# A change to a kernel

A Trainium2 kernel in raw Bass. Each change is traced through the code before it is run; then its result is given, and at the end why.

## The inputs

From the reference program:

~~~python
D_MODEL = 2048
BATCH = 1
SEQ = 256
DEPTH = 1
DEC_BATCH = 8
DEC_SEQ = 8
PAST_LEN = 2048
PAGE_SIZE = 128
N_META = 16
MIX_WIDTH = D_MODEL
GLA_WIDTH = MIX_WIDTH // 2
GLA_HEADS = 4
GLA_DV = GLA_WIDTH // GLA_HEADS
GLA_DK = GLA_DV // 2
GLA_KEY_WIDTH = GLA_HEADS * GLA_DK
GLA_RANK = 16
GLA_GATE_NORM = 16.0
GLA_CHUNK = 64
S5_WIDTH = MIX_WIDTH - GLA_WIDTH
S5_GROUP = 16
S5_GROUPS = S5_WIDTH // S5_GROUP
S5_STATE = 64
N_GROUPS = 4
EXPERTS_PER_GROUP = 8
N_EXPERTS = N_GROUPS * EXPERTS_PER_GROUP
EXPERT_HIDDEN = D_MODEL // 4
TOP_K = 2
EXPERT_BLOCK = 128
EPS = 1e-6
IN_COLS = 2 * GLA_KEY_WIDTH + 2 * GLA_WIDTH + GLA_RANK + S5_WIDTH
kernel_name = 'hymba_gla_s5_hmoe_step'
~~~

## The kernel

This version passes the check below. Parts that the changes do not touch are left out, as marked.

~~~python
import math
from contextlib import ExitStack
import concourse.bass as bass
from concourse import mybir
F32 = mybir.dt.float32
I32 = mybir.dt.int32
U32 = mybir.dt.uint32
BF16 = mybir.dt.bfloat16
ALU = mybir.AluOpType
ACT = mybir.ActivationFunctionType
AX = mybir.AxisListType
D = 2048
KT = D // 128
N_META, SEQ, NSEQ, DSEQ = 16, 256, 8, 8
NPRE = N_META + SEQ
NS = NSEQ * DSEQ
T = NPRE + NS
TO = SEQ + NS
# ... lines 19 to 27 left out
CL = 32
# ... lines 29 to 32 left out
SPC = CL // DSEQ
NG, EPG, NE, HID = 4, 8, 32, 512
CAP = 32
EPR = 4
SLOTS = EPR * CAP
NA = 2 * TO
NOVF = (NA - 1) // (CAP + 1)
NROUND = NE // EPR
# ... lines 41 to 74 left out
    def sync(self):
        if self.n:
            self.eng.wait_ge(self.sem, self.n)
class Region:
    def __init__(self, arena, start, size):
        self.arena, self.at, self.end = arena, start, start + size
    def take(self, *shape, parts=128):
        n = int(math.prod(shape))
        a = self.arena[0:parts, self.at:self.at + n]
        self.at += n
        assert self.at <= self.end, (self.at, self.end)
        if len(shape) == 1:
            return a
        names = "abcd"[:len(shape)]
        return a.rearrange(f"p ({' '.join(names)}) -> p {' '.join(names)}", **dict(zip(names[1:], shape[1:])))
# ... lines 90 to 94 left out
def build(nc, A):
    ctx = ExitStack()
    with ctx:
        def sem(name):
            return ctx.enter_context(nc.semaphore(name))
        arena = ctx.enter_context(nc.sbuf_tensor("arena", [128, ARENA], F32))
        ps = ctx.enter_context(nc.psum_tensor("ps", [128, 8, 512], F32))
# ... lines 102 to 122 left out
        rT = ra.take(8, TO)
# ... lines 124 to 129 left out
        glu_t = [Region(arena, ra.at - 384, 384).take(TO), Region(arena, at_g - T, T).take(TO)]
        xr = arena[0:XT_ROWS, at_v:at_v + 3 * D].rearrange("p (t d) -> p t d", t=3)
# ... lines 132 to 146 left out
        Psel = r.take(3, SLOTS)
        slot = r.take(SLOTS)
        destf = r.take(3, 2)
        toki = r.take(3).bitcast(I32)
        rowid = r.take(1).bitcast(I32)
        fold, slotL = r.take(128), r.take(128)
        Psel2 = Region(arena, r.at, 384).take(3, SLOTS)
        hsel, gfinX = r.take(512), r.take(512)
        xrow0 = Region(arena, at_c + D, D).take(D)
# ... lines 156 to 162 stand in the diff
        GUs = r.take(HID)
        Hs = r.take(4, CAP)
        HT = r.take(4, CAP)
        xrow = r.take(D)
        diag = Region(arena, r.at - D, D).take(3, 4, 128)
        rt = Region(arena, at_b + SIZE_B - 1024, 1024)
        mixT = Region(arena, at_c, SIZE_C).take(16, TO)
        r = Region(arena, at_c, SIZE_C)
        Os = r.take(D)
        slotB, ewtB = r.take(2, TO), r.take(2, TO)
        Wh, Wsel = r.take(2, TO), r.take(TO)
        row_scale, tok = r.take(128), r.take(3, 2)
        r = Region(arena, at_c, 8 * TO)
# ... lines 176 to 179 left out
        r = Region(arena, at_c + 8 * TO, 8 * TO)
# ... lines 181 to 185 left out
        r = Region(arena, at_c + 8 * TO, 512)
# ... lines 187 to 194 left out
        zT = r.take(8, TO)
        at_S = r.at
        S = r.take(H, DV)
# ... lines 198 to 213 left out
        hrow = Region(arena, at_d, 6144).take(3, D)
        hn = Region(arena, at_d + 6144, 6144).take(3, D)
# ... lines 216 to 229 left out
        at_x2 = r.at
        Hp = [r.take(2, 4, NCK + 1) for _ in range(2)]
        dec = [r.take(4, NCK) for _ in range(2)]
        KT_ = r.take(128)
        r = Region(arena, at_x2, 2688)
        Kexp = r.take(SPC, 128)
        Vn = [r.take(DV) for _ in range(2)]
        gT = gmix
# ... lines 238 to 243 stand in the diff
        r = Region(arena, at_x + 128, 128)
        br, ssp, hss = r.take(NL), r.take(3, 8), r.take(8)
        hT = [Region(arena, at_x2 + 2 * TO * b, 2 * TO).take(2, TO) for b in range(2)]
        r = rt
        ewt = r.take(3, 2)
        slotp = r.take(1)
        slotpi = r.take(1).bitcast(I32)
        ovexp = r.take(EPR * NOP).bitcast(I32)
# ... lines 252 to 256 left out
        sloti = r.take(SLOTS).bitcast(I32)
        r = Region(arena, at_b + D + 2 * TO, KT * SLOTS - 2 * TO)
# ... lines 259 to 269 left out
        logT = Region(arena, at_b + D, 2 * TO).take(2, TO, parts=NL)
        r = Region(arena, at_b + D + KT * SLOTS, HID + 4 * CAP + 4 * CAP)
        ovcmp = r.take(EPR * NOP, NE)
        ovf = r.take(EPR * NOP)
        hjunk = Region(arena, at_x2 + 4 * TO, 256).take(256)
# ... lines 275 to 357 left out
        piece_loaded = [sem(f"piece_loaded{i}") for i in range(12)]
# ... lines 359 to 370 left out
        out_a, out_b = sem("out_a"), sem("out_b")
        diag_ready = sem("diag_ready")
        spread_done = sem("spread_done")
        wstep, whalf, wsel_ready = sem("wstep"), sem("whalf"), sem("wsel_ready")
        sc_done = sem("sc_done")
        sc_added = sem("sc_added")
# ... lines 377 to 384 left out
        gains_spread, gfin_ready = sem("gains_spread"), sem("gfin_ready")
# ... lines 386 to 399 left out
        TR = [128, 128, 64]
# ... lines 401 to 419 left out
        def _(sp):
# ... lines 421 to 489 left out
            def expert_weights(e, first, pieces, fine=False):
                step = 1 if fine else 2
                for j in pieces[::step]:
# ... lines 493 to 501 left out
                    sp.dma_start(arena[:, 2048 * j:2048 * (j + step)],
                                 src[bass.ds(e, 1), :, 2048 * at:2048 * (at + step)].rearrange("e p n -> (e p) n"))\
                        .then_inc(piece_loaded[j], 16)
# ... lines 505 to 509 left out
            def store_rows(c):
                cols = slice(256 * c, 256 * c + 256)
# ... lines 512 to 514 left out
                sp.dma_start(hn_rows[SEQ:TO, cols], hrow[0:NS, 2, cols]).then_inc(hn_stored, 16)
            for i in range(2, 8):
# ... lines 517 to 522 left out
                if i == 6:
# ... lines 524 to 526 left out
                    sp.wait_ge(piece_loaded[8], 16)
                    sp.wait_ge(piece_loaded[10], 16)
                    down = A["w_down"][0, 1].rearrange("(p k) n -> p (k n)", k=4)
                    sp.dma_start(arena[:, at_d + 6144:at_d + 6144 + 4096], down[:, 0:4096]).then_inc(piece_loaded[8], 16)
                    sp.dma_start(next_down[2], down[:, 4096:6144]).then_inc(piece_loaded[10], 16)
# ... lines 532 to 535 left out
            sp.dma_start(next_down[3], A["w_down"][0, 1].rearrange("(p k) n -> p (k n)", k=4)[:, 6144:8192])\
                .then_inc(piece_loaded[11], 16)
            sp.wait_ge(piece_loaded[2], 16)
            sp.dma_start(next_first[1], A["w_up"][0, 1].rearrange("(p k) n -> p (k n)", k=KT)[:, 0:2048])\
                .then_inc(piece_loaded[2], 16)
            sp.wait_ge(logits_done, 1)
            sp.wait_ge(h_ss, 24)
            sp.wait_ge(piece_loaded[0], 16)
            sp.dma_start(next_first[0], A["w_gate"][0, 1].rearrange("(p k) n -> p (k n)", k=KT)[:, 0:2048])\
                .then_inc(piece_loaded[0], 16)
            expert_weights(1, 1, [1, 3, 4, 6, 5, 7], True)
            sp.wait_ge(piece_loaded[0], 32)
            sp.wait_ge(piece_loaded[2], 32)
# ... lines 549 to 551 left out
            sp.wait_ge(piece_loaded[8], 32)
            sp.wait_ge(piece_loaded[10], 32)
            expert_weights(2, 1, [8, 9, 10, 11])
            with sp.Fori(3, NE - EPR) as e:
# ... lines 556 to 558 left out
            with sp.If(n_over > 0):
                with sp.Fori(0, NOP) as o:
                    for i in range(EPR):
                        e = sp.value_load(ovexp[0:1, bass.ds(EPR * o + i, 1)], min_val=0, max_val=NE - 1)
                        expert_weights(e, EPR * o + (NE - EPR + i), range(12))
                sp.nop()
            for i in range(EPR):
# ... lines 566 to 571 stand in the diff
            sp.wait_ge(y_scattered, 32)
        @block.gpsimd
        def _(pool):
            gp = nc.gpsimd
            st = Steps(pool, pool_steps)
            def keep(ap, pattern, base, mult, count=masks_made):
# ... lines 578 to 773 left out
            st(gp.iota(sloti, pattern=[[1, SLOTS]], base=0, channel_multiplier=0))
# ... lines 775 to 784 left out
            st(gp.tensor_copy(slotp, slotpi))
# ... lines 786 to 788 left out
            for x in range(2):
                st(gp.tensor_tensor(fold2[:, x], ident[:, 2 * CAP * x:2 * CAP * x + CAP],
                                    ident[:, 2 * CAP * x + CAP:2 * CAP * x + 2 * CAP], ALU.add))
            st(gp.tensor_copy(slotL.rearrange("p (x s) -> p x s", x=4), bc(sloti[:, SLOTS - CAP:SLOTS].unsqueeze(1), 1, 4)))
            st(gp.tensor_scalar(slotq, slotp, float(SLOTS * (NROUND - 1)), None, ALU.add))
            st(gp.tensor_tensor(x4h, hmask, iota32[:, 0:EPR], ALU.mult))
            st.sync()
            st(gp.tensor_scalar(slotL, slotL, float(SLOTS * (NROUND - 1)), None, ALU.add))
            st(gp.tensor_tensor(fold.rearrange("p (x s) -> p x s", x=4), bc(fold2[:, 0:1], 1, 4), bc(fold2[:, 1:2], 1, 4),
                                ALU.add))
# ... lines 799 to 804 stand in the diff
            pool.wait_ge(h_ss, 24)
            pool.wait_ge(gains_loaded, 3 * 16)
            for x in range(4):
                pool.dma_start(gfinX[CAP * x:CAP * x + CAP], A["g_final"][512 * x:512 * x + 512]
                               .rearrange("(a d) -> a d", a=1).broadcast_to([CAP, 512])).then_inc(gains_loaded, 16)
# ... lines 810 to 812 left out
            pool.indirect_dma_start(out=xrow0, out_offset=None, in_=hn_rows,
                                    in_offset=bass.IndirectOffsetOnAxis(ap=rowid, axis=0),
                                    bounds_check=TO - 1, oob_is_err=False).then_inc(rows_loaded, 16)
            pool.wait_ge(spread_done, 2)
            gp.memset(xrow, 0.0).then_inc(xrow_cleared, 1)
            pool.wait_ge(xrow_cleared, 2)
            for m in range(1, NROUND):
# ... lines 820 to 822 left out
                pool.indirect_dma_start(out=xrow, out_offset=None, in_=hn_rows,
                                        in_offset=bass.IndirectOffsetOnAxis(ap=rowid, axis=0),
                                        bounds_check=TO - 1, oob_is_err=False).then_inc(rows_loaded, 16)
# ... lines 826 to 835 left out
        def _(act):
# ... lines 837 to 848 left out
            sc.activation(prm[:, LR:LDT + 1, :], ps[:, 4, 0:3 * NJ].rearrange("p (a j) -> p a j", a=3), ACT.Copy)\
# ... lines 850 to 853 left out
            def square(t):
# ... lines 855 to 857 left out
                ejunk = arena[0:XT_ROWS, D * (t % 2):D * (t % 2) + D]
# ... lines 859 to 868 left out
            sc.activation(MAG4, pr(X), ACT.Exp, scale=float(LC)).then_inc(trig_ready, 1)
            sc.activation(pr(SI), pr(R_), ACT.Sin).then_inc(trig_ready, 1)
            sc.activation(pr(CO), pr(CARG), ACT.Sin).then_inc(trig_ready, 1)
            def copy_states():
                act.wait_ge(prm_turned, 2)
                sc.activation(dR, ps[:, 4, 5 * NJ:6 * NJ], ACT.Copy).then_inc(vec_ready, 1)
                sc.activation(vecs, ps[:, 4, 3 * NJ:3 * NJ + 20], ACT.Copy).then_inc(vec_ready, 1)
                sc.activation(gT2, ps[:, 4, 3 * NJ + 20:3 * NJ + 36], ACT.Copy).then_inc(vec_ready, 1)
                act.wait_ge(xn_turned, 12)
                sc.activation(h0.rearrange("p r b j -> p (r b j)"), ps[:, 7, :], ACT.Copy).then_inc(h0_ready, 1)
            def copy_c():
                for i in range(4):
                    act.wait_ge(pad_turned, i + 1)
                    out = CT[:, i // 2, 4 * (i % 2):4 * (i % 2) + 4, :].rearrange("p c x -> p (c x)")
                    sc.activation(out, ps[:, CB[i], :], ACT.Copy).then_inc(ct_ready, 1)
# ... lines 884 to 890 left out
            def decay(c):
# ... lines 892 to 896 left out
                for q in range(4):
                    j = 4 * c + q
                    sc.activation(dec[c % 2][:, q], s5mask, ACT.Copy, scale=MAG4[:, j:j + 1]).then_inc(dec_ready, 1)
            def keep_last(c):
# ... lines 901 to 907 left out
                for r_ in range(2):
                    sc.activation(hp[:, r_, :, NPC:NCK:DSEQ // LC],
                                  h0[:, r_, :, 4 * c:4 * c + 4].rearrange("p s q -> p q s"), ACT.Copy).then_inc(hl_saved, 1)
# ... lines 911 to 917 left out
            def evacuate(p):
# ... lines 919 to 928 left out
                elif kind == "a":
                    act.wait_ge(xn_turned, 12)
                    sc.activation(aT, src, ACT.Copy).then_inc(proj_read, 1)
# ... lines 932 to 952 left out
                elif kind == "r":
                    sc.activation(rT[:, i, :], src[:, 0:TO], ACT.Silu).then_inc(proj_read, 1)
                else:
                    if i >= 2:
                        act.wait_ge(mix_s5, i - 1)
                    sc.activation(glu_t[i % 2], src[:, 0:TO], ACT.Sigmoid, bias=bglu[:, i:i + 1]).then_inc(proj_read, 1)
# ... lines 959 to 975 left out
            def copy_v(c):
# ... lines 977 to 979 left out
                sc.activation(Vn[c % 2], ps[:, 4, 0:DV], ACT.Copy).then_inc(v_copied, 1)
            def read_o(c):
                if c >= 1:
                    act.wait_ge(o_done, c)
                    st(sc.activation(junk, ps[:, 6, 0:DV], ACT.Square, accum_out=gss[:, c - 1:c]))
                    sc.activation(o_all[:, c - 1, :], ps[:, 6, 0:DV], ACT.Copy).then_inc(o_read, 1)
            def scale_o(chunks):
                for c in chunks:
                    sc.activation(o_all[:, c, :], o_all[:, c, :], ACT.Copy, scale=gss[:, 16 + c:17 + c]).then_inc(o_scaled, 1)
# ... lines 989 to 1025 left out
            for i in range(2):
                act.wait_ge(hl_turned, i + 1)
                sc.activation(hlT[:, 3 * i:3 * i + 3, :], ps[:, 2 + i, 0:384].rearrange("p (a b) -> p a b", b=128),
                              ACT.Copy).then_inc(hl_copied, 1)
            load_table(ACT.Sqrt)
            act.wait_ge(stores, 6 * 16)
            for i in range(8):
                for t in range(3):
# ... lines 1034 to 1036 left out
                    sc.activation(hjunk[0:TR[t]], hrow[0:TR[t], t, 256 * i:256 * i + 256], ACT.Square,
                                  accum_out=ssp[0:TR[t], t, i:i + 1]).then_inc(h_ss, 1)
                for k in range(2):
                    act.wait_ge(hn_turned, 2 * i + k + 1)
                    sc.activation(hT[i % 2][:, k, :], ps[:, 2 + k, 0:TO], ACT.Copy).then_inc(hnT_ready, 1)
            act.wait_ge(logits_done, 1)
            sc.activation(logT[:, 1], ps[64:64 + NL, 7, 0:TO], ACT.Copy).then_inc(logitsT_ready, 1)
            act.wait_ge(h_rstd, 1)
            sc.activation(hss[:, 0:3], hss[:, 0:3], ACT.Sqrt).then_inc(h_rstd, 1)
            def scale_h(t):
                sc.activation(hn[0:TR[t], t, :], hrow[0:TR[t], t, :], ACT.Copy, scale=tok[0:TR[t], t, 1:2])\
                  .then_inc(hn_ready, 1)
            load_table(ACT.Exp)
            for i in range(2):
# ... lines 1051 to 1057 stand in the diff
                act.wait_ge(gu_turned, n + 1)
                sc.activation(Hs, gate_up(i)[:, :, 0, :], ACT.Silu).then_inc(silu_ready, 1)
                if last:
                    return
                first = isinstance(m, int) and m == 0
# ... lines 1063 to 1068 stand in the diff
                    for x in range(2):
                        sc.activation(Os[CAP * i_:CAP * i_ + CAP, 512 * x:512 * x + 512],
                                      ps[CAP * x:CAP * x + CAP, 6 + i_ % 2, :], ACT.Copy).then_inc(out_a, 1)
            def copy_gains(quarters):
                for x in quarters:
                    act.wait_ge(gains_spread, x + 1)
                    sc.activation(gfin[:, 512 * x:512 * x + 512], ps[:, 2 + x % 2, :], ACT.Copy).then_inc(gfin_ready, 1)
            load_table(ACT.Silu)
            expert(0, 0, 0)
            expert(0, 1, None)
# ... lines 1079 to 1081 left out
            expert(0, 2, None)
            expert(0, 3, 1)
            with act.Fori(1, NROUND - 1) as m:
                expert(m, 0, None)
                expert(m, 1, None)
                expert(m, 2, None)
                expert(m, 3, m + 1)
            n_over = act.value_load(novf[0:1, 0:1], min_val=0, max_val=NOP)
            with act.If(n_over > 0):
                with act.Fori(0, NOP) as o:
                    expert(o + (NROUND - 1), 0, o + (NROUND - 1))
                    for i in range(1, EPR):
                        expert(o + (NROUND - 1), i, None)
                act.nop()
            def token_root(t):
                act.wait_ge(last_added, 2 * (t + 1))
                sc.activation(hn[0:TR[t], t, :], hrow[0:TR[t], t, :], ACT.Square, accum_out=ssum[0:TR[t], 8 + t:9 + t])\
                  .then_inc(fin_rstd[t], 1)
                act.wait_ge(fin_ss[t], 1)
# ... lines 1101 to 1110 stand in the diff
            load_table(ACT.Silu)
            act.wait_ge(hsel_done, 1)
            sc.activation(hsel, ps[:, 6, :], ACT.Copy).then_inc(hsel_copied, 1)
# ... lines 1114 to 1120 stand in the diff
        @block.vector
        def _(dve):
            ve = nc.vector
            st = Steps(dve, dve_steps)
            def mean(t):
                v = xss[0:XT_ROWS, t:t + 1]
                dve.wait_ge(xn_sq, t + 1)
                ve.tensor_scalar(v, v, 1.0 / D, EPS, ALU.mult, ALU.add).then_inc(xn_rstd, 1)
# ... lines 1129 to 1180 left out
            for r_ in range(2):
# ... lines 1182 to 1186 left out
                for g2 in range(2):
                    half = slice(64 * g2, 64 * g2 + 64)
                    st(ve.tensor_tensor(padv[half, :, g2, :], ta[half], tc[half], ALU.subtract if r_ == 0 else ALU.add))
            def powers_b(c):
                js = slice(4 * c, 4 * c + 4)
# ... lines 1192 to 1224 left out
            def copy_kernel(c):
                dve.wait_ge(pad_turned, 4 + 2 * c + 1)
                ve.tensor_copy(KT_, ps[:, YB[c % 2], TO:TO + 128]).then_inc(bu_read, 1)
# ... lines 1228 to 1371 left out
            def add_states(c, which=None):
                sample = c >= NCP
                for s_ in which or range(SPC if sample else 1):
                    dve.wait_ge(st_done, st_count(c) + (4 * (s_ // 2) + 3 + s_ % 2 if sample else 2))
                    for h_ in range(H):
                        b_, at = state_bank(c, s_, h_)
# ... lines 1378 to 1437 left out
            ve.tensor_scalar(hss[:, 0:3], hss[:, 0:3], 1.0 / D, EPS, ALU.mult, ALU.add).then_inc(h_rstd, 1)
            dve.wait_ge(logitsT_ready, 1)
            ve.tensor_tensor(logT[:, 0], logT[:, 1], ps[0:NL, 7, 0:TO], ALU.add).then_inc(logitsT_ready, 1)
# ... lines 1441 to 1487 left out
            st(ve.tensor_scalar(u2[2], u2[0], CAP - 0.5, None, ALU.is_ge))
            st(ve.scalar_tensor_tensor(out=u2[3], in0=eid, scalar=float(CAP), in1=u2[0], op0=ALU.mult, op1=ALU.add))
            st.sync()
            st(ve.scalar_tensor_tensor(out=u2[4], in0=u2[2], scalar=float(NO_ROW), in1=u2[3], op0=ALU.mult, op1=ALU.add))
            st.sync()
            for t in range(3):
                ve.tensor_scalar(Psel2[:, t], slot, u2[4][:, t, 0:1], None, ALU.is_equal).then_inc(p_half, 1)
            for t in range(3):
                dve.wait_ge(p_half, t + 1)
                ve.scalar_tensor_tensor(out=Psel[:, t], in0=slot, scalar=u2[4][:, t, 1:2], in1=Psel2[:, t],
                                        op0=ALU.is_equal, op1=ALU.add).then_inc(p_ready, 1)
            st(ve.tensor_copy(cnt, ps[:, 4, 3 * NE:4 * NE]))
            st.sync()
            st(ve.tensor_scalar(t32[0], cnt, 1.0, 1.0 / CAP, ALU.max, ALU.mult))
            st.sync()
            st(ve.tensor_scalar(t32[1], t32[0], -(CAP + 1) / (2.0 * CAP), MAGIC, ALU.add, ALU.add))
# ... lines 1504 to 1515 left out
            ve.tensor_scalar(rowid, ps[:, 1, 0:1], -1.0, float(NO_ROW), ALU.mult, ALU.add).then_inc(row_known, 1)
# ... lines 1517 to 1528 left out
            st(ve.tensor_scalar(u2[1], u2[1], float(NE - 1), float(CAP), ALU.add, ALU.mult))
# ... lines 1530 to 1536 left out
            st(ve.tensor_tensor(ovcmp[0:1], bc(ovc[0:1, :].unsqueeze(1), 1, EPR * NOP),
                                bc(iota32[0:1, 0:EPR * NOP].unsqueeze(2), 2, NE), ALU.is_le))
            st.sync()
            st(ve.tensor_reduce(ovf[0:1], ovcmp[0:1], AX.X, ALU.add))
            st(ve.tensor_scalar(ov[0:1, 0:1], ovc[0:1, NE - 1:NE], 0.0, float(NOP), ALU.is_gt, ALU.mult))
            st.sync()
            st(ve.tensor_scalar(ovf[0:1], ovf[0:1], float(NE - 1), None, ALU.min))
# ... lines 1544 to 1548 left out
            def to_diagonals():
                for t in range(3):
                    for k in range(4):
                        src = (destf, ewt)[k // 2][0:TR[t], t, k % 2:k % 2 + 1]
                        ve.tensor_scalar(diag[0:TR[t], t, k, 0:TR[t]], ident[0:TR[t], 0:TR[t]], src, None, ALU.mult)\
                            .then_inc(diag_ready, 1)
            def spread_copies():
                for i, dst in enumerate((slotB, ewtB)):
                    dve.wait_ge(spread_done, i + 1)
                    ve.tensor_copy(dst, ps[:, 4 + 2 * i:6 + 2 * i, 0:TO]).then_inc(spread_copied, 1)
            def way_back(m, column=slotp):
                if isinstance(m, int) and m == 0:
                    dve.wait_ge(spread_copied, 2)
                elif column is not slotp:
                    dve.wait_ge(wsel_ready, m)
                    dve.wait_ge(sc_done, 6 * m)
                else:
                    dve.wait_ge(whalf, m)
                    ve.tensor_scalar(slotp, slotp, float(SLOTS), None, ALU.add).then_inc(wstep, 1)
                    dve.wait_ge(wstep, m)
                    dve.wait_ge(wsel_ready, m)
                    dve.wait_ge(sc_done, 6 * m)
                ve.scalar_tensor_tensor(out=Wh, in0=slotB, scalar=column, in1=ewtB, op0=ALU.is_equal, op1=ALU.mult)\
# ... lines 1572 to 1585 stand in the diff
                    x_parts(inputs, xT if first else xT2)
                    if sel is not None and not start:
                        select(sel)
# ... lines 1589 to 1594 stand in the diff
                    select(sel)
                elif ahead is not None and not late:
                    name_row(ahead)
                if i and inputs is not None:
                    x_parts(inputs)
                dve.wait_ge(silu_ready, n + 1)
                ve.tensor_tensor(HT, Hs, gate_up(i)[:, :, 1, :], ALU.mult)\
                    .then_inc(hid_ready, 1)
                if back:
                    add_part(m - 1, 5)
                if late:
                    to_diagonals()
                elif back:
                    way_back(m, column)
                elif sel is not None and not start:
                    select(sel)
# ... lines 1611 to 1616 stand in the diff
                    for x in range(2, 4):
                        ve.tensor_copy(Os[CAP * i_:CAP * i_ + CAP, 512 * x:512 * x + 512],
                                       ps[CAP * x:CAP * x + CAP, 6 + i_ % 2, :]).then_inc(out_b, 1)
                if late:
                    spread_copies()
                    name_row(ahead)
                    way_back(m, column)
            def name_row(m):
                dve.wait_ge(rows_named, m + 1)
                ve.tensor_scalar(row_scale, ident, ps[:, 3, 1:2], None, ALU.mult)
                ve.tensor_scalar(rowid, ps[:, 3, 0:1], -1.0, float(NO_ROW), ALU.mult, ALU.add).then_inc(row_known, 1)
# ... lines 1628 to 1630 left out
            def x_parts(m, to=xT):
# ... lines 1632 to 1636 left out
                for i in range(4):
# ... lines 1638 to 1640 left out
                    ve.tensor_tensor(to[:, 4 * i:4 * i + 4], ps[:, 2 + i % 2, :].rearrange("p (k t) -> p k t", k=4),
                                     bc(gT[:, 4 * i:4 * i + 4].unsqueeze(2), 2, SLOTS), ALU.mult)\
                      .then_inc((xT_a, xT_b)[i % 2], 1)
            def select(m):
                dve.wait_ge(p_ready, 3 * m)
                ve.tensor_scalar(slot, slot, float(SLOTS), None, ALU.add).then_inc(p_step, 1)
                dve.wait_ge(p_step, m)
                for t in range(3):
                    ve.tensor_scalar(Psel[:, t], slot, destf[:, t, 0:1], None, ALU.is_equal).then_inc(p_half, 1)
                dve.wait_ge(p_half, 3 * m + 3)
                for t in range(3):
                    ve.scalar_tensor_tensor(out=Psel[:, t], in0=slot, scalar=destf[:, t, 1:2], in1=Psel[:, t],
                                            op0=ALU.is_equal, op1=ALU.add).then_inc(p_ready, 1)
            expert(0, 0, 0, None, 1)
            expert(0, 1, None, 1)
            expert(0, 2, None)
            expert(0, 3, 1, None, 2)
            dve.wait_ge(hn_ready, 3)
            with dve.Fori(1, NROUND - 1) as m:
                expert(m, 0, None, m + 1)
                expert(m, 1, None)
                expert(m, 2, None)
                expert(m, 3, m + 1, None, m + 2)
            dve.wait_ge(whalf, NROUND - 1)
            st(ve.tensor_scalar(slotp, slotp, float(SLOTS), None, ALU.add))
            st.sync()
            n_over = dve.value_load(novf[0:1, 0:1], min_val=0, max_val=NOP)
            with dve.If(n_over > 0):
                with dve.Fori(0, NOP) as o:
                    expert(o + (NROUND - 1), 0, o + NROUND, None, o + (NROUND + 1))
                    for i in range(1, EPR):
                        expert(o + (NROUND - 1), i, None)
                dve.nop()
            def last_norm(t):
                rr = slice(0, TR[t])
                x_ = ssum[rr, 8 + t:9 + t]
                dve.wait_ge(fin_rstd[t], 1)
                ve.tensor_scalar(x_, x_, 1.0 / D, EPS, ALU.mult, ALU.add).then_inc(fin_ss[t], 1)
                dve.wait_ge(fin_rstd[t], 2)
                ve.reciprocal(ssum[rr, 12 + t:13 + t], x_).then_inc(fin_ss[t], 1)
                dve.wait_ge(fin_ss[t], 2)
                ve.scalar_tensor_tensor(out=hn[rr, t, :], in0=hrow[rr, t, :], scalar=ssum[rr, 12 + t:13 + t],
                                        in1=gfin[rr], op0=ALU.mult, op1=ALU.mult).then_inc(fin_ready, 1)
            m_last = n_over + (NROUND - 1)
            dve.wait_ge(rconst, 2)
# ... lines 1686 to 1691 stand in the diff
                ve.tensor_scalar(Psel[:, t], slotL, destf[:, t, 0:1], None, ALU.is_equal).then_inc(p_half, 1)
            dve.wait_ge(p_half, 3 * (m_last + 3))
# ... lines 1694 to 1710 stand in the diff
            dve.wait_ge(rowf_ready, 1)
            ve.tensor_tensor(rowf, rowf, xcol, ALU.add).then_inc(rowf_ready, 1)
            dve.wait_ge(rowf_ready, 2)
            ve.tensor_copy(row_p, rowf).then_inc(rows_ready, 1)
            ve.tensor_scalar(rowc, rowf, 4.0 * SEQ, 4.0 * NO_ROW, ALU.is_lt, ALU.mult).then_inc(rowf_ready, 1)
# ... lines 1716 to 1723 left out
            ve.tensor_tensor(HT, Hs, gate_up(EPR - 1)[:, :, 1, :], ALU.mult)\
# ... lines 1725 to 1731 left out
            ve.tensor_scalar(ssq[:, 1:2], ps[:, 1, 2:3], 1.0 / D, EPS, ALU.mult, ALU.add).then_inc(yq_root, 1)
            dve.wait_ge(yq_root, 2)
            ve.reciprocal(ssq[:, 2:3], ssq[:, 1:2]).then_inc(yq_root, 1)
# ... lines 1735 to 1737 left out
            ve.scalar_tensor_tensor(out=yq, in0=yq, scalar=ssq[:, 2:3], in1=gfinX, op0=ALU.mult, op1=ALU.mult)\
                .then_inc(yq_final, 1)
        @block.tensor
        def _(pe):
# ... lines 1742 to 1748 left out
            def repeat_turns(count):
                for k in range(count):
                    te.transpose(ps[:, 7, 0:XT_ROWS], xr[:, 1, k % KT:D:KT], ident[0:XT_ROWS, 0:XT_ROWS])
            for n in range(12):
# ... lines 1753 to 1756 left out
                for k in range(4):
                    mm = te.transpose(ps[:, XB[n % 4], XT_ROWS * k:XT_ROWS * k + XT_ROWS],
                                      xr[:, t, 4 * g + k:D:KT], ident[0:XT_ROWS, 0:XT_ROWS])
# ... lines 1760 to 1801 left out
            def s5_in(c):
# ... lines 1803 to 1805 left out
                te.transpose(ps[:, YB[c % 2], TO:TO + 128], KT_, ident).then_inc(pad_turned, 1)
# ... lines 1807 to 1846 left out
            def gla_back(c):
# ... lines 1848 to 1858 left out
                if c:
                    te.matmul(ps[:, 6, 0:DV], PTm[c % 2], Vn[c % 2], start=True, stop=False, skip_group_check=True)
                    for s_ in range(SPC if sample else 1):
                        for h_ in range(H):
                            rows = slice(CL * h_, CL * h_ + CL)
                            lhs = qexp[:, h_, s_, :] if sample else qT[:, c, h_, :]
                            rhs = sstate[c - NCP][:, s_, h_] if sample else S[:, h_]
                            last = s_ == (SPC if sample else 1) - 1
# ... lines 1867 to 1873 left out
            def states(c, s_, heads):
                for h_ in heads:
                    rows = slice(CL * h_, CL * h_ + CL)
                    b_, at = state_bank(c, s_, h_)
# ... lines 1878 to 1983 left out
            for i in range(8):
# ... lines 1985 to 1987 left out
                for t in range(3):
# ... lines 1989 to 1992 left out
                    for m in range(16):
# ... lines 1994 to 1996 left out
                        else:
                            for x in range(2):
                                mm = te.matmul(ps[NS * x:NS * x + NS, OB[i % 2][t], 0:128], mixT[:, m, SEQ:TO],
# ... lines 2000 to 2013 left out
            for t in range(3):
                mm = te.transpose(ps[0:TR[t], 4, NL * t:NL * t + NL], logT[:, 0, 128 * t:128 * t + TR[t]], ident[0:NL, 0:NL])
# ... lines 2016 to 2018 left out
            for t in range(4):
                for t2 in range(min(t + 1, 3)):
                    mm = te.matmul(ps[:, 4, NE * t:NE * t + NE], (tri16 if t2 == t else ones16)[0:TR[t2]], M01[0:TR[t2], t2, :],
# ... lines 2022 to 2024 left out
            def gather(m):
# ... lines 2026 to 2029 left out
                for i in range(4):
# ... lines 2031 to 2034 left out
                    for k in range(4):
                        for t in range(3):
                            mm = te.matmul(ps[:, 2 + i % 2, SLOTS * k:SLOTS * (k + 1)], hn[0:TR[t], t, 4 * i + k:D:KT],
                                           Psel[0:TR[t], t, :], start=(t == 0), stop=(t == 2))
                    mm.then_inc(x_turned, 1)
            def name_first_rows():
                for t in range(3):
                    pe.wait_ge(p_ready, t + 1)
                    mm = te.matmul(ps[:, 1, 0:2], Psel[0:TR[t], t, :], tok[0:TR[t], t, :], start=(t == 0), stop=(t == 2))
# ... lines 2044 to 2046 left out
            def name_rows(m):
                pe.wait_ge(p_ready, 3 * (m + 1))
                for t in range(3):
                    mm = te.matmul(ps[:, 3, 0:2], Psel[0:TR[t], t, :], tok[0:TR[t], t, :], start=(t == 0), stop=(t == 2))
                mm.then_inc(rows_named, 1)
            def turn_rows(m, quarters=range(4)):
# ... lines 2053 to 2055 left out
                for i in quarters:
# ... lines 2057 to 2062 left out
                    for k in range(4):
                        out = ps[:, 2 + i % 2, SLOTS * k:SLOTS * (k + 1)]
                        if first:
                            mm = te.transpose(out, xrow0[:, 4 * i + k:D:KT], ident)
                        else:
                            mm = te.matmul(out, xrow[:, 4 * i + k:D:KT], row_scale, start=True, stop=True)
                    mm.then_inc(x_turned, 1)
            def spread():
                pe.wait_ge(diag_ready, 12)
                for k in range(4):
                    if k >= 2:
                        pe.wait_ge(out_a, 2 * k - 2)
                        pe.wait_ge(out_b, 2 * k - 2)
                    for t in range(3):
                        mm = te.matmul(ps[:, 4 + k, 128 * t:128 * t + TR[t]], ones[0:TR[t], :],
# ... lines 2078 to 2101 stand in the diff
                for t in range(3):
                    te.matmul(ps[:, 1, 0:1], Psel[0:TR[t], t, :], tok[0:TR[t], t, 0:1], start=(t == 0), stop=(t == 2))
                pe.wait_ge(wrow_ready, 1)
                pe.wait_ge(rconst, 2)
                te.matmul(ps[:, 1, 1:2], fold[SLOTS - CAP:SLOTS, :], wrow[SLOTS - CAP:SLOTS], start=True, stop=True)\
                  .then_inc(rows_named, 1)
                pe.wait_ge(last_added, 6)
                for t in range(3):
                    for x in range(4):
                        mm = te.matmul(ps[CAP * x:CAP * x + CAP, 6, :], Psel[0:TR[t], t, CAP * x:CAP * x + CAP],
                                       hrow[0:TR[t], t, 512 * x:512 * x + 512], start=(t == 0), stop=(t == 2))
                mm.then_inc(hsel_done, 1)
            def spread_gains(quarters):
                pe.wait_ge(gains_loaded, 7 * 16)
                for x in quarters:
                    if x >= 2:
                        pe.wait_ge(gfin_ready, x - 1)
                    te.matmul(ps[:, 2 + x % 2, :], ones[CAP * x:CAP * x + 1, :], gfinX[CAP * x:CAP * x + 1, :],
                              start=True, stop=True).then_inc(gains_spread, 1)
            def expert(m, i, inputs, ahead=None, turned=None, over=False, ending=False):
                n, first = EPR * m + i, isinstance(m, int) and m == 0
                rows, xt = m if turned is None else turned, xT2 if over else xT
# ... lines 2124 to 2126 left out
                last = ending and i == EPR - 1
                if start:
                    name_first_rows()
                    turn_rows(0, range(2))
                else:
                    if over and i == 0:
# ... lines 2133 to 2146 stand in the diff
                        pe.wait_ge(piece_loaded[2 * q + 2], 16 * (n + 1))
                    elif last or late or (first and i == 2 and q == 1):
                        loads = (3 if q == 1 else 2) if last else n
# ... lines 2150 to 2155 stand in the diff
                                           (next_first[up] if late and q == 0 else wpiece[4 * (q // 2) + 2 * up + q % 2])
                                           [:, HID * at:HID * at + HID],
                                           start=(q == 0 and k == 0), stop=(q == 3 and k == 1))
                        if k == 1:
# ... lines 2160 to 2171 stand in the diff
                    turn_rows(inputs)
                if ahead is not None and not late:
                    name_rows(ahead)
                pe.wait_ge(gu_copied, n + 1)
                if start:
                    pe.wait_ge(rconst, 2)
                for k in range(4):
                    at = 256 * (i % 2) + 2 * CAP * k
                    mm = te.matmul(ps[:, 1, at:at + 2 * CAP], GUs[:, k:HID:4], fold2.rearrange("p x t -> p (x t)"),
                                   start=True, stop=True)
                mm.then_inc(gu_turned, 1)
                if back:
                    add_back(m - 1, 5)
# ... lines 2185 to 2187 left out
                if not first or i >= 2:
                    pe.wait_ge(out_a, 2 * (n - 1))
                    pe.wait_ge(out_b, 2 * (n - 1))
                for k in range(4):
                    if k % 2 == 0:
                        pe.wait_ge(piece_loaded[8 + k], 16 * (n + 1))
                    elif last or (late and k == 3):
                        pe.wait_ge(piece_loaded[8 + k], 32 if last and k == 3 else 16)
                    for x in range(4):
                        mm = te.matmul(ps[CAP * x:CAP * x + CAP, 6 + i % 2, :], HT[:, k, :],
# ... lines 2198 to 2200 left out
                if late:
                    spread()
                    name_rows(ahead)
            expert(0, 0, 0)
            expert(0, 1, None, 1)
            expert(0, 2, None)
            expert(0, 3, 1)
            with pe.Fori(1, NROUND - 1) as m:
                expert(m, 0, None, m + 1)
                expert(m, 1, None)
                expert(m, 2, None)
                expert(m, 3, m + 1)
            pe.wait_ge(small_done, 1)
            n_over = pe.value_load(novf[0:1, 0:1], min_val=0, max_val=NOP)
            with pe.If(n_over > 0):
                with pe.Fori(0, NOP) as o:
                    for i in range(EPR):
                        expert(o + (NROUND - 1), i, None, None, o + NROUND, True)
                pe.nop()
            for i in range(EPR):
                expert(n_over + (NROUND - 1), i, None, None, NROUND - 1, False, True)
            pe.wait_ge(yq_ss, 1)
            te.matmul(ps[:, 1, 2:3], fold, ssq[:, 0:1], start=True, stop=True).then_inc(yq_folded, 1)
# ... lines 2224 to 2229 left out
def kernel(**inputs):
# ... lines 2231 to 2236 left out
    for name in _INS:
        a = _np.ascontiguousarray(inputs[name])
# ... lines 2239 to 2245 left out
~~~

## The check

Each version is built for the chip and then run in the instruction-level simulator with its race detector on. The run must end, and the outputs must be finite and agree with the reference within bounds. A version can fail by a data race, a semaphore race, a deadlock, NaN or inf, wrong values, a read of memory that it has not written, or a refusal by the build. The simulator fills memory that was never written with NaN and refuses most reads of bytes that still belong to an earlier tile.

## Change 1, to the kernel above

~~~diff
--- before.py
+++ after.py
@@ -156,7 +156,7 @@
         yq = Region(arena, at_c + D, 512).take(512)
         xcol, wrow, wq, rowf, rowc = r.take(1), r.take(1), r.take(1), r.take(1), r.take(1)
         row_p, row_s = r.take(1).bitcast(I32), r.take(1).bitcast(I32)
-        ssq, slotq = r.take(4), r.take(1)
+        ssq, slotq, slot3 = r.take(4), r.take(1), r.take(1)
         fold2, x4h = r.take(2, CAP), r.take(EPR)
         r = Region(arena, at_b + D, SIZE_B - D)
         xT = r.take(KT, SLOTS)
@@ -238,6 +238,8 @@
         gfin = Region(arena, at_x2, 2688).take(D)
         xT2 = Region(arena, at_x2, 2688).take(KT, SLOTS)
         next_first = [arena[:, at_x2:at_x2 + 2048], xrow]
+        Wsel3 = Region(arena, at_x2 + D, 640).take(TO)
+        Os3 = xrow[:, 0:512]
         hlT = Region(arena, at_x2, 2688).take(6, 128)
         r = Region(arena, at_x2 + D, 640)
         Wr = r.take(KT, NL)
@@ -566,6 +568,7 @@
                 order = [0, 2, 1, 3, 4, 6, 5, 7, 8, 9, 10, 11] if i == EPR - 1 else range(12)
                 expert_weights(NE - EPR + i, EPR * n_over + (NE - EPR + i), order, i == EPR - 1)
             outs = [A["y_prompt"][0, 0:128, :], A["y_prompt"][0, 128:256, :], A["y_sample"].rearrange("b t d -> (b t) d")]
+            sp.wait_ge(piece_loaded[11], 32)
             for t in range(3):
                 sp.wait_ge(fin_ready, t + 1)
                 sp.dma_start(outs[t], hn[0:TR[t], t, :]).then_inc(y_stored, 16)
@@ -799,6 +802,10 @@
             st(gp.tensor_tensor(x4h[:, 0:2], x4h[:, 0:2], x4h[:, 2:4], ALU.add))
             st.sync()
             st(gp.tensor_tensor(xcol, x4h[:, 0:1], x4h[:, 1:2], ALU.add))
+            st.sync()
+            st(gp.tensor_scalar(slot3, xcol, -float(CAP), float(2 * CAP), ALU.mult, ALU.add))
+            st.sync()
+            st(gp.tensor_tensor(slot3, slot3, slotq, ALU.add))
             st.sync()
             pool.sem_inc(rconst, 1)
             pool.wait_ge(logits_done, 1)
@@ -1051,7 +1058,7 @@
                 act.wait_ge(ex_in, i + 1)
                 x_ = (x4.rearrange("p t g -> p (t g)"), x1.rearrange("p t g -> p (t g)"))[i]
                 sc.activation(x_, x_, ACT.Exp).then_inc(ex_out, 1)
-            def expert(m, i, inputs, last=False):
+            def expert(m, i, inputs, last=False, ending=False):
                 n = EPR * m + i
                 if isinstance(n, int) and n == 0:
                     act.wait_ge(small_done, 1)
@@ -1063,6 +1070,9 @@
                 if first and i == 0:
                     return
                 act.wait_ge(weights_used, 12 * (n + 1))
+                if ending:
+                    sc.activation(Os3[:, 0:256], ps[:, 6, 0:256], ACT.Copy).then_inc(out_a, 2)
+                    return
                 if not first:
                     act.wait_ge(sc_done, 6 * m)
                 for i_ in (0, 1) if first and i == 1 else (i,):
@@ -1101,10 +1111,9 @@
                 sc.activation(ssum[0:TR[t], 8 + t:9 + t], ssum[0:TR[t], 8 + t:9 + t], ACT.Sqrt).then_inc(fin_rstd[t], 1)
             m_last = n_over + (NROUND - 1)
             expert(m_last, 0, m_last)
+            copy_gains((0, 1, 2, 3))
             expert(m_last, 1, None)
-            copy_gains((0, 1))
-            expert(m_last, 2, None)
-            copy_gains((2, 3))
+            expert(m_last, 2, None, False, True)
             load_table(ACT.Sqrt)
             for t in range(3):
                 token_root(t)
@@ -1114,7 +1123,7 @@
             expert(m_last, 3, None, True)
             load_table(ACT.Sqrt)
             act.wait_ge(yq_ready, 1)
-            act.wait_ge(sc_done, 6 * m_last + 6)
+            act.wait_ge(sc_done, 6 * m_last + 12)
             sc.activation(Os[:, 0:512], yq, ACT.Square, accum_out=ssq[:, 0:1]).then_inc(yq_ss, 1)
             act.wait_ge(yq_root, 1)
             sc.activation(ssq[:, 1:2], ssq[:, 1:2], ACT.Sqrt).then_inc(yq_root, 1)
@@ -1572,14 +1581,14 @@
                     .then_inc(whalf, 1)
                 dve.wait_ge(whalf, m + 1)
                 ve.tensor_tensor(Wsel, Wh[:, 0], Wh[:, 1], ALU.add).then_inc(wsel_ready, 1)
-            def add_part(m, i, last=False):
+            def add_part(m, i, ending=False, last=False):
                 t, j = i // 2, i % 2
-                b_ = 2 if last and j else 4
-                dve.wait_ge(sc_done, 6 * m + i + 1)
+                b_ = 2 if ending and j else 4
+                dve.wait_ge(sc_done, 6 * m + i + (7 if last else 1))
                 d_ = hrow[0:TR[t], t, 1024 * j:1024 * j + 1024]
                 ve.tensor_tensor(d_, d_, ps[0:TR[t], b_:b_ + 2, :].rearrange("p b c -> p (b c)"), ALU.add)\
                     .then_inc(last_added if last else sc_added, 1)
-            def expert(m, i, inputs, ahead=None, sel=None, column=slotp):
+            def expert(m, i, inputs, ahead=None, sel=None, column=slotp, ending=False):
                 n, first = EPR * m + i, isinstance(m, int) and m == 0
                 back, start, late = i == 0 and not first, first and not i, first and i == 1
                 if i == 0 and inputs is not None:
@@ -1589,6 +1598,9 @@
                 if back:
                     for x in range(5):
                         add_part(m - 1, x)
+                if ending:
+                    for x in range(6):
+                        add_part(m, x, True)
                 dve.wait_ge(weights_used, 12 * n + 8)
                 ve.tensor_copy(GUs, ps[:, 0, :]).then_inc(gu_copied, 1)
                 if start:
@@ -1611,6 +1623,9 @@
                 if start:
                     return
                 dve.wait_ge(weights_used, 12 * (n + 1))
+                if ending:
+                    ve.tensor_copy(Os3[:, 256:512], ps[:, 6, 256:512]).then_inc(out_b, 2)
+                    return
                 if not first:
                     dve.wait_ge(sc_done, 6 * m)
                 for i_ in (0, 1) if late else (i,):
@@ -1686,6 +1701,10 @@
             expert(m_last, 0, None, None, None, slotq)
             dve.wait_ge(wsel_ready, m_last + 1)
             ve.tensor_reduce(wrow, Wsel, AX.X, ALU.add).then_inc(wrow_ready, 1)
+            ve.scalar_tensor_tensor(out=Wh, in0=slotB, scalar=slot3, in1=ewtB, op0=ALU.is_equal, op1=ALU.mult)\
+                .then_inc(whalf, 1)
+            dve.wait_ge(whalf, m_last + 2)
+            ve.tensor_tensor(Wsel3, Wh[:, 0], Wh[:, 1], ALU.add).then_inc(wsel_ready, 1)
             expert(m_last, 1, None)
             dve.wait_ge(p_ready, 3 * (m_last + 2))
             for t in range(3):
@@ -1694,17 +1713,13 @@
             for t in range(3):
                 ve.scalar_tensor_tensor(out=Psel[:, t], in0=slotL, scalar=destf[:, t, 1:2], in1=Psel[:, t],
                                         op0=ALU.is_equal, op1=ALU.add).then_inc(p_ready, 1)
-            expert(m_last, 2, None)
+            expert(m_last, 2, None, None, None, slotp, True)
             n = EPR * m_last + (EPR - 1)
-            add_part(m_last, 0, True)
-            add_part(m_last, 1, True)
-            add_part(m_last, 2, True)
+            for x in range(6):
+                add_part(m_last, x, True, True)
             dve.wait_ge(gfin_ready, 4)
             last_norm(0)
-            add_part(m_last, 3, True)
-            add_part(m_last, 4, True)
             last_norm(1)
-            add_part(m_last, 5, True)
             dve.wait_ge(rows_named, NROUND + 1)
             ve.tensor_copy(wq, ps[:, 1, 1:2]).then_inc(wq_ready, 1)
             ve.tensor_scalar(rowf, ps[:, 1, 0:1], -4.0, 4.0 * NO_ROW, ALU.mult, ALU.add).then_inc(rowf_ready, 1)
@@ -2078,24 +2093,46 @@
                                        diag[0:TR[t], t, k, 0:TR[t]], start=True, stop=True)
                     if k % 2:
                         mm.then_inc(spread_done, 1)
-            def add_back(m, i, last=False):
+            def add_back(m, i):
                 t, j = i // 2, i % 2
-                b_ = 2 if last and i % 2 else 4
-                rows = slice(0, SLOTS - CAP if last else SLOTS)
                 if i == 0:
-                    if last:
-                        pe.wait_ge(sc_added, 6 * m)
-                    done = EPR - 1 if last else EPR
-                    pe.wait_ge(out_a, 2 * EPR * m + 2 * done)
-                    pe.wait_ge(out_b, 2 * EPR * m + 2 * done)
+                    pe.wait_ge(out_a, 2 * EPR * (m + 1))
+                    pe.wait_ge(out_b, 2 * EPR * (m + 1))
                     pe.wait_ge(wsel_ready, m + 1)
-                elif not last:
+                else:
                     pe.wait_ge(sc_added, 6 * m + i)
-                elif i >= 2:
+                for x in range(2):
+                    mm = te.matmul(ps[0:TR[t], 4 + x, :], Wsel[:, 128 * t:128 * t + TR[t]],
+                                   Os[:, 1024 * j + 512 * x:1024 * j + 512 * x + 512], start=True, stop=True)
+                mm.then_inc(sc_done, 1)
+            def add_back_pair(m, i):
+                t, j = i // 2, i % 2
+                if i == 0:
+                    pe.wait_ge(gfin_ready, 4)
+                    pe.wait_ge(sc_added, 6 * m)
+                    pe.wait_ge(out_a, 2 * EPR * m + 4)
+                    pe.wait_ge(out_b, 2 * EPR * m + 4)
+                    pe.wait_ge(wsel_ready, m + 1)
+                elif t == 1:
+                    pe.wait_ge(sc_added, 6 * m + i - 1)
+                for x in range(2):
+                    mm = te.matmul(ps[0:TR[t], 4 - 2 * j + x, :], Wsel[0:2 * CAP, 128 * t:128 * t + TR[t]],
+                                   Os[0:2 * CAP, 1024 * j + 512 * x:1024 * j + 512 * x + 512], start=True, stop=True)
+                mm.then_inc(sc_done, 1)
+            def add_back_third(m, i):
+                t, j = i // 2, i % 2
+                if i == 0:
+                    pe.wait_ge(out_a, 2 * EPR * m + 6)
+                    pe.wait_ge(out_b, 2 * EPR * m + 6)
+                    pe.wait_ge(wsel_ready, m + 2)
+                if i < 2:
+                    pe.wait_ge(sc_added, 6 * m + 5 + i)
+                else:
                     pe.wait_ge(last_added, i - 1)
                 for x in range(2):
-                    mm = te.matmul(ps[0:TR[t], b_ + x, :], Wsel[rows, 128 * t:128 * t + TR[t]],
-                                   Os[rows, 1024 * j + 512 * x:1024 * j + 512 * x + 512], start=True, stop=True)
+                    g = slice(CAP * (2 * j + x), CAP * (2 * j + x) + CAP)
+                    mm = te.matmul(ps[0:TR[t], 4 - 2 * j + x, :], Wsel3[g, 128 * t:128 * t + TR[t]], Os3[g, :],
+                                   start=True, stop=True)
                 mm.then_inc(sc_done, 1)
             def take_rows(m):
                 pe.wait_ge(p_ready, 3 * (m + 3))
@@ -2133,14 +2170,13 @@
                         gather(rows)
                     pe.wait_ge(xT_a, 2 * rows + 2)
                     pe.wait_ge(xT_b, 2 * rows + 2)
-                if last:
-                    pe.wait_ge(gfin_ready, 4)
-                    for x in range(4):
-                        add_back(m, x, True)
                 for q in range(4):
                     if start:
                         pe.wait_ge((xT_a, xT_b)[q % 2], q // 2 + 1)
-                    if last and q == 3:
+                    if last and q < 3:
+                        add_back_third(m, 2 * q)
+                        add_back_third(m, 2 * q + 1)
+                    if last and q == 2:
                         take_rows(m)
                     if q % 2 == 0:
                         pe.wait_ge(piece_loaded[2 * q], 16 * (n + 1))
@@ -2150,6 +2186,8 @@
                         pe.wait_ge(piece_loaded[2 * q - 1], 16 * loads)
                         pe.wait_ge(piece_loaded[2 * q + 1], 16 * loads)
                     for k in range(2):
+                        if ending and i == 2 and q == 2 and k == 1:
+                            pe.wait_ge(sc_added, 6 * m + 4)
                         for x in range(4):
                             up, at = x // 2, 2 * k + x % 2
                             mm = te.matmul(ps[CAP * x:CAP * x + CAP, 0, :], xt[:, 4 * q + at, CAP * i:CAP * i + CAP],
@@ -2160,12 +2198,13 @@
                             mm.then_inc(weights_used, 2)
                         if back and q in (1, 2):
                             add_back(m - 1, 2 * (q - 1) + k)
-                        if last and q < 2 and k == 1:
-                            add_back(m, 4 + q, True)
                     if start and q < 2:
                         turn_rows(0, range(2 + q, 3 + q))
-                    if ending and i in (1, 2) and q == 1:
-                        spread_gains((2 * i - 2, 2 * i - 1))
+                    if ending and i == 1 and q in (1, 2):
+                        spread_gains((2 * q - 2, 2 * q - 1))
+                    if ending and i == 2 and q < 3:
+                        add_back_pair(m, 2 * q)
+                        add_back_pair(m, 2 * q + 1)
                 if back:
                     add_back(m - 1, 4)
                 elif i and inputs is not None:
~~~

### Trace

1. The diff, hunk by hunk.
- `slot3`: one new word in the constants region, shifting `fold2` and `x4h`.
- `Wsel3`: `at_x2 + D`, 320 words. `Os3`: first 512 words of `xrow`.
- SP: a new wait for `piece_loaded[11]` at 32 before the output stores.
- Pool: two instructions make `slot3` before `rconst`.
- ACT `expert`: an `ending` branch copies `ps[:, 6, 0:256]` into `Os3`, `out_a` += 2. `copy_gains` is moved earlier. The wait before `Os` is reused becomes `sc_done` 6m+12.
- DVE: `add_part` gets `ending`/`last`; `expert` runs six `add_part`s when ending, then copies `ps[:, 6, 256:512]`, `out_b` += 2. `Wsel3` is built, and the order of final adds changes.
- PE: `add_back` is split into `add_back`, `add_back_pair` (banks 4,5 / 2,3) and `add_back_third`. `take_rows` moves from q = 3 to q = 2, and `spread_gains` moves wholly into expert 1.

2. `slot3` value and order. `slotq` = p + 896 and `xcol` = p//32, by its use as the quarter index. So `slot3` = -32·(p//32) + 64 + p + 896 = 960 + p%32, the third expert's slots repeated in each quadrant. Each step has an `st.sync()`, and `pool.sem_inc(rconst, 1)` follows. DVE reads it after `dve.wait_ge(rconst, 2)`. The region's capacity is in left-out lines; growth is 4 bytes.

3. Is `Wh` rewritten while `Wsel` still reads it? `dve.wait_ge(wsel_ready, m_last + 1)` precedes the rewrite. `way_back` left `whalf` at m+1, so the new increment gives m+2, which is what is waited for. `Wsel3` raises `wsel_ready` to m+2, matched by the PE's third pass. `Wsel3` occupies `at_x2`+2048..+2368, beyond `gfin` and `xT2` (2048 words each).

4. Is `xrow` free for `Os3`? Its last reader is `turn_rows` for round 7, PE work preceding the last experts. The `Os3` writes wait for `weights_used` 12(n+1) of expert 2, later in PE order, and the Trainium skill says matmuls complete in program order. The Pool's gather for round 7 precedes `turn_rows`. Closed.

5. Do the moved gains deadlock? PE expert 1, q = 1, writes quarters 0,1 to banks 2,3. At q = 2, x = 2 waits `gfin_ready` 1 and x = 3 waits 2. ACT reaches `copy_gains` after its expert 0, whose inputs come from PE expert 0, already issued. ACT's expert 1 needs `gu_turned`, issued after q = 3. No cycle.

6. `add_back_pair`, with base B = 6m. Before i = 0 the waits are `gfin_ready` 4 (banks 2,3 read), `sc_added` B, `out_a`/`out_b` 8m+4 (experts 0 and 1), and `wsel_ready` m+1. Parts 0,1 write banks 4,5 and 2,3. Part 2 waits `sc_added` B+1, part 3 waits B+2. Parts 4,5 have no wait of their own; is a bank overwritten unread? At q = 2, k = 1 the line `pe.wait_ge(sc_added, 6 * m + 4)` comes first, covering parts 2 and 3. DVE runs parts 0–3 on `sc_done` B+1..B+4, issued at q = 0 and 1, so the wait is reachable. DVE's parts 4,5 come before its `weights_used` wait, and PE needs none of the later DVE work there.

7. `add_back_third`, in expert 3. i = 0 waits `out_a`/`out_b` 8m+6, `wsel_ready` m+2 and `sc_added` B+5; i = 1 waits B+6. Banks 4,5 and then 2,3 are free. i = 2..5 wait `last_added` 1..4, meaning the same bank's previous part has been read. DVE waits `sc_done` B+7..B+12. Quadrant g = 2j+x of `Os3` holds output columns 512g, agreeing with `ps[CAP * x:CAP * x + CAP, 6 + i % 2, :]`. Each K=32 row tile goes to its own bank (4, 5, 2, 3). Closed.

8. `take_rows` at q = 2 waits `last_added` 6. All six thirds are issued by then, two each at q = 0, 1, 2, so it is reachable. It writes bank 6 after the `out_a`/`out_b` waits of step 7, so `Os3` has been copied out. The ACT wait `sc_done` 6m+12 keeps `Os` until all pair and third products are done. `piece_loaded[11]` receives 16 from the early `next_down[3]` load and 16 from the fine last load, so 32 is reached.

9. The copies out of bank 6 in expert 2. ACT: `act.wait_ge(weights_used, 12 * (n + 1))`, then `sc.activation(Os3[:, 0:256], ps[:, 6, 0:256], ...)`. DVE: `dve.wait_ge(weights_used, 12 * (n + 1))`, then `ve.tensor_copy(Os3[:, 256:512], ps[:, 6, 256:512])`. What orders the two? The semaphores nearby are `out_a` and `out_b`, raised by them and waited for by PE alone. Earlier, ACT raises `silu_ready` before DVE's `HT`, but both engines then wait for the same PE event and are released together.

10. Does it matter that the columns are disjoint? Both operands span all 128 partitions of bank 6, hence all four quadrants. The Trainium skill's PSUM page states that a ScalarE read and a VectorE read of one bank and quadrant at once raise `PSUM_COLLISION`, disjoint columns included, with reads mostly returning wrong data. The ordinary code does otherwise: ACT takes partitions `CAP * x` for x in 0,1 (0–63) and DVE takes x in 2,3 (64–127), different quadrants of one bank. The ending branch has replaced the partition split by a column split and lost that separation.

11. Could one copy be delayed past the other by other work? ACT's last work before the wait is the `Hs` activation, DVE's is `HT`; both are done before PE can finish the down products. Nothing else sits between. The overlap occurs on essentially every schedule, and in any case nothing orders it.

12. Weighing. The counts for `sc_done`, `sc_added`, `last_added`, `whalf` and `wsel_ready` agree, and values and banks are consistent in the other changed parts. The one fault is the simultaneous ACT and DVE read of PSUM bank 6 over the same quadrants. The forecast is a PSUM bank conflict reported as a race in the last round's third expert.

Verdict before the run: it fails with a data race (chance of passing: 12 in 100).

### Result

The version failed with a data race.

~~~text
PsumBankConflict: PSUM bank conflict (core 0): DVE READ(ps) and the earlier Activation READ(ps) both use PSUM bank 6, partitions 0-31, and nothing orders them: the earlier instruction is Activation instruction #613 and engine DVE is only synchronized with Activation instructions through #612.
Prior Instruction I-1967 : ACT Activation out=[dt.float32@arena_set+29440:[[53188, 128], [1, 256]]] in=[dt.float32@ps_set+3072:[[4096, 128], [1, 256]], 0, 1, 0] func=ActivationFunctionType.Copy  update:S[out_a]+=2
Current Instruction I-3654 : DVE TensorCopy out=[dt.float32@arena_set+29696:[[53188, 128], [1, 256]]] in=[dt.float32@ps_set+3328:[[4096, 128], [1, 256]]]  update:S[out_b]+=2
~~~

## Trying a fix

Steps 9 and 10 found this. The READ(ps) by Activation #613 is the `ps[:, 6, 0:256]` copy with `out_a` += 2; the DVE TensorCopy is `ps[:, 6, 256:512]` with `out_b` += 2. Both occupy bank 6, partitions 0-31, and DVE is synchronized only through #612. The repair restores the partition split.

~~~diff
--- before.py
+++ after.py
@@ -1072,5 +1072,5 @@
                 act.wait_ge(weights_used, 12 * (n + 1))
                 if ending:
-                    sc.activation(Os3[:, 0:256], ps[:, 6, 0:256], ACT.Copy).then_inc(out_a, 2)
+                    sc.activation(Os3[0:2 * CAP], ps[0:2 * CAP, 6, :], ACT.Copy).then_inc(out_a, 2)
                     return
                 if not first:
@@ -1625,5 +1625,5 @@
                 dve.wait_ge(weights_used, 12 * (n + 1))
                 if ending:
-                    ve.tensor_copy(Os3[:, 256:512], ps[:, 6, 256:512]).then_inc(out_b, 2)
+                    ve.tensor_copy(Os3[2 * CAP:4 * CAP], ps[2 * CAP:4 * CAP, 6, :]).then_inc(out_b, 2)
                     return
                 if not first:
~~~

ACT now reads partitions 0-63 and DVE 64-127, so the two copies share no quadrant of bank 6. Together they still fill all 128 by 512 words of `Os3`, and both increments stay 2, so `add_back_third` sees the same counts. No space is added. The remaining risk is a later fault that the first one hid, in the reuse of `xrow`, the third products or the earlier `take_rows`; the traced waits there look complete. Chance of passing: 84 in 100.

The patched version passed the check.

The patched version passed, so splitting the two copies by partition removes the reported conflict, and the check found no second fault behind it; it was not run on a chip. The patch cures the fault and does not only quiet the check. It adds no wait, keeps the counts of `out_a` and `out_b`, and gives up neither the overlap of the two copies nor any other part of the change.

## Why change 1 failed

Conflicts between two engines in PSUM go by bank and 32-partition quadrant, not by address, reads against reads included; the message and the PSUM page of the Trainium skill both rest on this. Before the change the copies were kept apart by `CAP * x`, with x in 0, 1 on ACT and 2, 3 on DVE.

A chip would be harmed if the reads overlap in time: the page measures `PSUM_COLLISION` and mostly wrong data. This kernel on a chip: not run.

The trace in hindsight. Steps 9 and 10 decided it: the missing order, then the shared quadrants. Step 11's "essentially every schedule" is a timing estimate that the message does not establish; it says only that nothing orders the pair. Step 4 rests partly on left-out lines of the Pool loop, step 2 on an inferred `xcol` and on a region whose size is not printed, and step 8 on left-out load lines. The patched version, which changes only the two copies, passes, so the simulator accepts the `slot3` values, the `Wsel3` and `Os3` reuse, and the `sc_added`, `last_added` and `piece_loaded` counts. It settles none of these for a chip.

To carry over. When two engines access one PSUM bank, reads included, check that they keep to different 32-partition quadrants, since different columns are not enough, or that a wait orders the two accesses.
